# A change to a kernel

A Trainium2 kernel in Tile. Each change is traced through the code before it is run; then its result is given, and at the end why.

## The inputs

From the reference program:

~~~python
D_MODEL = 1024
BATCH = 1
SEQ = 512
DEPTH = 1
NSA_HEADS = 8
NSA_KV_GROUPS = 2
NSA_HEAD_DIM = 64
NSA_WIDTH = NSA_HEADS * NSA_HEAD_DIM
NSA_KV_WIDTH = NSA_KV_GROUPS * NSA_HEAD_DIM
CMP_LEN = 32
CMP_STRIDE = 16
CMP_HIDDEN = 256
SEL_BLOCK = 64
SEL_TOPN = 16
WINDOW = 512
Q_BLOCK = 128
ROPE_THETA = 500000.0
ROPE_DIM = NSA_HEAD_DIM // 4
RET_HEADS = 4
RET_QK_DIM = 128
RET_V_DIM = 256
RET_QK_WIDTH = RET_HEADS * RET_QK_DIM
RET_V_WIDTH = RET_HEADS * RET_V_DIM
RET_CHUNK = 128
RET_ROPE_BASE = 10000.0
RMS_EPS = 1e-6
GN_EPS = 1e-6
PROJ_SIZES = (
    NSA_WIDTH,
    NSA_KV_WIDTH,
    NSA_KV_WIDTH,
    NSA_KV_WIDTH,
    NSA_KV_WIDTH,
    NSA_KV_WIDTH,
    NSA_KV_WIDTH,
    NSA_HEADS * 3,
    NSA_WIDTH,
    RET_QK_WIDTH,
    RET_QK_WIDTH,
    RET_V_WIDTH,
    RET_V_WIDTH,
    D_MODEL,
    D_MODEL,
)
PROJ_TOTAL = sum(PROJ_SIZES)
kernel_name = "hybrid_nsa_retention_gated_block"
_drawn_inputs = setup_inputs
def setup_inputs(seed: int = 0) -> dict:
    key = jax.random.key(seed)
    ks = jax.random.split(key, 16)
    f32 = jnp.float32
    nrm = lambda k, shape, fan_in: jax.random.normal(k, shape, f32) * (fan_in ** -0.5)
    cmp_in = CMP_LEN * NSA_HEAD_DIM
    return {
        "x": jax.random.normal(ks[0], (BATCH, SEQ, D_MODEL), f32),
        "norm_pre": 1.0 + 0.05 * jax.random.normal(ks[1], (D_MODEL,), f32),
        "w_in": nrm(ks[2], (D_MODEL, PROJ_TOTAL), D_MODEL),
        "b_nsa_gate": 0.1 * jax.random.normal(ks[3], (NSA_HEADS * 3,), f32),
        "cmp_pe_k": 0.02 * jax.random.normal(ks[4], (CMP_LEN, NSA_HEAD_DIM), f32),
        "cmp_w1_k": nrm(ks[5], (cmp_in, CMP_HIDDEN), cmp_in),
        "cmp_w2_k": nrm(ks[6], (CMP_HIDDEN, NSA_HEAD_DIM), CMP_HIDDEN),
        "cmp_pe_v": 0.02 * jax.random.normal(ks[7], (CMP_LEN, NSA_HEAD_DIM), f32),
        "cmp_w1_v": nrm(ks[8], (cmp_in, CMP_HIDDEN), cmp_in),
        "cmp_w2_v": nrm(ks[9], (CMP_HIDDEN, NSA_HEAD_DIM), CMP_HIDDEN),
        "w_nsa_o": nrm(ks[10], (NSA_WIDTH, D_MODEL), NSA_WIDTH),
        "w_ret_o": nrm(ks[11], (RET_V_WIDTH, D_MODEL), RET_V_WIDTH),
        "w_out": nrm(ks[12], (D_MODEL, D_MODEL), D_MODEL),
        "norm_post": 1.0 + 0.05 * jax.random.normal(ks[13], (D_MODEL,), f32),
    }
def setup_inputs(seed=0):
    import zlib
    import numpy as np
    out = dict(_drawn_inputs(seed))
    spreads = {}
    factors = {'b_nsa_gate': 8.0, 'cmp_pe_k': 64.0, 'cmp_pe_v': 8.0}
    for name, (base, spread) in spreads.items():
        noise = np.random.default_rng([zlib.crc32(name.encode()), seed]).standard_normal(out[name].shape)
        drawn = base * np.exp(spread * noise) if base else spread * noise
        out[name] = __import__('jax').numpy.asarray(drawn.astype(out[name].dtype))
    for name, factor in factors.items():
        out[name] = (out[name] * factor).astype(out[name].dtype)
    return out
~~~

## The kernel

This version passes the check below. Parts that the changes do not touch are left out, as marked.

~~~python
from contextlib import ExitStack
import numpy as np
import concourse.bass as bass
import concourse.tile as tile
from concourse import mybir
from concourse._compat import with_exitstack
from concourse.masks import make_identity
FT = mybir.dt.float32
FR = mybir.dt.float32r
BF = mybir.dt.bfloat16
AF = mybir.ActivationFunctionType
OP = mybir.AluOpType
AX = mybir.AxisListType
PSUM = bass.MemoryType.PSUM
P = 128
SEQ, D = 512, 1024
NT = SEQ // P
KD = D // P
# ... lines 19 to 22 left out
NR, NW = 4, 9
# ... lines 24 to 26 left out
LAG, PE_LAG = 55.0, 60.0
TAIL = {"act": 110.0, "dve": 82.0, "pool": 45.0}
MARGIN = 50.0
MARGINS = {'att_cmp': 400.0, 'att_head': 100.0, 'att_out': 100.0, 'att_sum': 20.0, 'att_unit': 100.0, 'compress': 800.0, 'ga_split': 1000.0, 'gates': 1300.0, 'h_sums': 250.0, 'keep': 600.0, 'kept': 1300.0, 'qk_end': 400.0, 'ret': 0.0, 'ret_state': 150.0, 's_early': 1000.0, 's_late': 800.0, 'seven_end': 1000.0, 'split_lo': 100.0, 'splitter': 250.0, 'tail_a': 0.0, 'tail_c': 20.0, 'tail_m': 250.0, 'tail_o': 1300.0, 'tail_q': 20.0, 'tail_qk': 600.0, 'tail_yb': 250.0, 'tail_z': 20.0, 'x_split': 20.0, 'zr_end': 150.0}
# ... lines 31 to 44 left out
class Order:
# ... lines 46 to 52 left out
        self.after = 0.0
        self.cos, self.n = [], 0
        self.flags = set()
        self.made = {}
    def spawn(self, gen, prio):
        k = self.made[gen.__name__] = self.made.get(gen.__name__, -1) + 1
        self.cos.append([prio, self.n, 0.0, gen, NUDGES.get((gen.__name__, k), 0.0)])
        self.n += 1
    def need(self, *names):
        return lambda: all(n in self.flags for n in names)
    def pe(self, cost, r=0.0, after=0.0):
        cost += 0.0 if after else self.after
        self.after = after
# ... lines 66 to 69 left out
    def op(self, e, cost, r=0.0, port=False):
        self.eng[e] = self.begin(e, r, port) + cost + ISSUE
        if port:
            self.port = self.eng[e]
        return self.eng[e] + TAIL[e]
    def dma(self, nbytes, r=0.0, n=1):
        for _ in range(n):
# ... lines 77 to 79 left out
            self.flying.append(self.eng["dma"] + 910 + BESIDE * self.beside)
# ... lines 81 to 111 left out
class Ring:
    def __init__(self, items, lag=0.0):
        self.free, self.lag = [(0.0, x) for x in items], lag
    def get(self):
        while not self.free:
            yield lambda: bool(self.free)
        r, x = self.free.pop(0)
        yield r + self.lag
        return x
    def put(self, x, r=0.0):
        self.free.append((r, x))
@with_exitstack
def block_kernel(ctx: ExitStack, tc, x, xT, x0s, ws, small, w2s, norm_post, rope_r, dmask, out):
    nc = tc.nc
    V, S, G, T, DMA = nc.vector, nc.scalar, nc.gpsimd, nc.tensor, nc.sync
    nc.alloc_sbuf_tensor("room", [P, 58 * 256], FT)
    low, made = nc.sbuf_base - 58 * 1024, {}
    def words(kb, n, dt=FT):
        key = int(kb * 1024), n, dt
        if key not in made:
            made[key] = nc.alloc_sbuf_tensor_at(f"{'words' if dt == FT else 'shorts'}{key[0]}_{n}", [P, n], dt,
                                                offset=low + key[0])
        return made[key].ap()
    def short(a):
        kb, n = next(k[:2] for k, t in made.items() if t.name == a.tensor.name)
        return bass.AP(tensor=words(kb / 1024, n, FR).tensor, offset=a.offset, ap=a.ap)
    sp = ctx.enter_context(tc.tile_pool(name="small", bufs=1))
    cp = ctx.enter_context(tc.tile_pool(name="const", bufs=1))
    wp = ctx.enter_context(tc.tile_pool(name="wts", bufs=1))
# ... lines 141 to 144 left out
    ep = ctx.enter_context(tc.tile_pool(name="end", bufs=1))
    pp = ctx.enter_context(tc.tile_pool(name="ps", bufs=1, space=PSUM))
    ctx.enter_context(tc.manual_schedule())
    arena_r = bp.tile([P, 70 * 256], FR, name="arena_r")
    def at(kb, n, dt=FT):
        o = int(kb * 256)
        if dt == FR:
            return arena_r[:, o:o + n]
        assert o + n <= 42 * 256
        return words(kb, n)
# ... lines 155 to 157 left out
    ACC, PS, PT, PO = (Ring(b, PE_LAG) for b in (banks[0:2], banks[2:4], banks[4:6], banks[6:8]))
    od = Order()
# ... lines 160 to 176 left out
    def act(o, i, func=AF.Copy, r=0.0, **kw):
        S.activation(o, i, func, **kw)
        return od.op("act", act_ns(o, i, lazy(kw.get("bias"), kw.get("scale"))) + (95 if "accum_out" in kw else 0), r)
# ... lines 180 to 185 left out
    def tt(o, a, b, op, r=0.0, e="dve"):
        (V if e == "dve" else G).tensor_tensor(o, a, b, op=op)
        if op == OP.pow:
            return od.op(e, 300 + 164 * size(o), r, True)
        return od.op(e, (1.042 * size(o) + 69 + max(part(a, 93), part(b, 93))) if e == "dve" else (2.36 * size(o) + 77), r, e == "pool" or near(o, a, b))
# ... lines 191 to 205 left out
    def tr(ps, a, idn, r=0.0):
        if a.tensor.name.startswith("words"):
            ps, a, idn = ps.bitcast(FR), short(a), identr if idn is ident else identp
        T.transpose(ps, a, idn)
        return od.pe(86 if a.dtype == FR else 108, r, 45.0 if a.dtype == FR else 31.0)
# ... lines 211 to 214 left out
    def sub_split(lo, src, hi, r, e="dve"):
        return tt(lo, src, f(hi), OP.subtract, r, e)
# ... lines 217 to 220 left out
    identr = cp.tile([P, P], FR, name="identr")
    V.tensor_copy(identr, ident)
    maskp_ = cp.tile([P, 512], FT, name="maskp")
    identp = words(52, 128, FR)
    V.tensor_copy(identp.rearrange("p (l c) -> p l c", l=16), ident.rearrange("p (c l) -> p l c", l=16))
    nhalf = cp.tile([P, 4], FT, name="nhalf")
    G.memset(nhalf, -0.5)
    hTh = hp_.tile([P, KD, SEQ], FR, name="hTh")
    hTl = hp_.tile([P, KD, SEQ], FR, name="hTl")
    qT = [at(4 * t, 1024, FR).rearrange("p (h c) -> p h c", h=8) for t in range(NT)]
# ... lines 231 to 237 stand in the diff
    qk = [at(44 + 4 * t, 1024, FR).rearrange("p (s c) -> p s c", s=2) for t in range(NT)]
    qk_h = [at(44 + 4 * t, 512, FR) for t in range(NT)]
    qk_l = [at(46 + 4 * t, 512, FR) for t in range(NT)]
    gbh = at(0, 4096, FR).rearrange("p (k c) -> p k c", k=8)
    gbl = at(16, 4096, FR).rearrange("p (k c) -> p k c", k=8)
    VR = Ring([])
    Rh, Rl = at(40, 512, FR), at(42, 512, FR)
    AHL = Ring([(at(60 + 2 * i, 256, FR), at(61 + 2 * i, 256, FR)) for i in range(2)])
    KNHL = Ring([(at(64 + 2 * i, 256, FR), at(65 + 2 * i, 256, FR)) for i in range(2)])
    gah = at(44, 2048, FR).rearrange("p (j c) -> p j c", j=4)
    gal = words(0, 2048, FR).rearrange("p (j c) -> p j c", j=4)
    MO_H = [at((32 if i < 4 else 36) + 2 * i, 512, FR) for i in range(8)]
    MO_L = [at((60 if i < 4 else 44) + 2 * i, 512, FR) for i in range(8)]
# ... lines 251 to 262 stand in the diff
    kf = [at(38 + t, 256) for t in range(NT)]
    GB = Ring([at(16 + 2 * i, 512) for i in range(2)])
    AM = Ring([at(24 + i, 256) for i in range(2)])
    Rf = at(26, 512)
    sgw = [None, at(30, 2048)]
    sgs = [words(50 + 2 * i, 512) for i in range(4)] + [sgw[1][:, i * 512:(i + 1) * 512] for i in range(4)]
    V0, V1 = [maskp_, at(22, 512), sgs[2], sgs[3]], [sgs[0], sgs[1], maskp_, at(22, 512)]
    G1 = []
    SH = []
    def sum_tiles():
        v = [words(4 * i, 1024, FR) for i in range(2, 7)] + [at(o, 1024, FR) for o in (40, 52, 56)]
# ... lines 274 to 279 left out
    s02, s1, s3, s21 = (dp.tile([P, n + 16], FT, name=f"s{i}")[:, 0:n] for i, n in enumerate((2048, 1024, 1024, 1024)))
    stab = [s02[:, 0:1024], s1, s02[:, 1024:2048], s3]
    two = lambda a: a.rearrange("p (j n) -> p j n", j=2)
    hsums = [(two(s02), s21.unsqueeze(1).broadcast_to([P, 2, 1024])), (s1, stab[0]), (s3, s1)]
# ... lines 284 to 286 left out
    for pieces in stream_shape():
        if pieces == "seven":
# ... lines 289 to 297 left out
            svoff.append(off)
            off += 4 * P * 1024
            continue
        if pieces in ("vpair", "pair", "out"):
# ... lines 302 to 306 left out
            for n, q in enumerate((b11, t3, t2, t4, t1, b21, b22)):
                if pieces != "out" and n in (1, 2, 4, 6):
                    w = {1: 2, 2: 1, 4: 0, 6: 3}[n]
                    sload[len(loads)] = w + 20 * (pieces == "vpair")
                    loads.append((stab[w], [1024]))
# ... lines 312 to 314 left out
        loads.append((off, pieces))
        off += P * sum(pieces)
        if svoff and len(loads) == behind[0]:
            for w in (11, 12, 10, 13):
                sload[len(loads)] = w
                loads.append((stab[w - 10], [1024]))
# ... lines 321 to 326 left out
    seq = [(o, a, i >= 4) for s in (vsums, psums, sums, osums) for i, (o, a) in enumerate(s)]
    for i, h in zip((4, 7, 9), hsums):
        seq[i:i] = [(*h, True)]
    def add_sums(n):
        for _ in range(n):
            o, a, add = seq[issued[0]]
            if add:
                G.dma_start(o, a, accum_op=OP.add)
            else:
                G.dma_start(o, a)
            od.sums(od.op("pool", 1000.0), 6000.0 if add else 3500.0)
            issued[0] += 1
    def weight_sums():
        yield od.need("hq")
        G.tensor_copy(mark, last[0])
# ... lines 342 to 344 left out
        G.tensor_copy(mark, szn[:, 0, 0:1])
# ... lines 346 to 348 left out
    WC = [tuple(at(44, 4480, FR)[:, (2 * p + i) * 280:(2 * p + i + 1) * 280] for i in range(2)) for p in range(KD)]
# ... lines 350 to 352 left out
    def load_next():
        i = len(raws)
        if i < len(loads):
            raw = rp.tile([P, 1024], FT, name="raw", tag="raw", bufs=NR)
            o, c, r = loads[i][0], 0, parts[2 * (i - NR) + 1][2] if i >= NR else 0.0
            for j, n in enumerate(loads[i][1]):
# ... lines 359 to 367 left out
            raws.append((raw, e + (EARLY if 6 <= i < 16 else 0.0)))
            for fn in hook.get(i, ()):
                fn()
    SB = {w + v: (at(o, 1024, FR), at(o + 4, 1024, FR)) for w, o in ((2, 24), (1, 8), (0, 24), (3, 8)) for v in (0, 20)}
# ... lines 372 to 374 left out
    HO = [(at(o, 512, FR), at(o + 2, 512, FR)) for o in (62,)] + [(at(66, 512, FR), at(40, 512, FR)),
        (at(42, 512, FR), words(54, 512, FR))] + [(words(o, 512, FR), words(o + 2, 512, FR)) for o in (0, 4)]
    def used_up(r):
        done.append(r)
    nxt = [0]
    def splitter():
        for i, (_, pieces) in enumerate(loads):
            n = sum(pieces)
            for k in range(2):
# ... lines 384 to 400 left out
                src = raws[i][0][:, k * m:(k + 1) * m]
                if late >= 0:
                    hi, lo = at(4 * late, 512, FR), at(4 * late + 2, 512, FR)
                elif i in sload:
                    hi, lo = (a[:, k * 512:(k + 1) * 512] for a in SB[sload[i]])
                elif p >= 3 * KD and own:
                    hi, lo = HO[p - 3 * KD]
                elif own:
                    hi, lo = WC[p - KD]
                else:
                    hi = wp.tile([P, 512], FR, name="whi", tag="whi", bufs=NW)
                    lo = wp.tile([P, 512], FR, name="wlo", tag="wlo", bufs=NW)
                vh, vl = hi[:, :m], lo[:, :m]
                if sload.get(i, 0) % 10 == 1:
                    e = act(vh, src, r=r, scale=-1.0)
                elif p:
                    e = cp_any(vh, src, r)
                else:
                    V.tensor_copy(vh, src)
                    e = od.op("dve", copy_ns(vh, src), r, True)
                od.spawn(split_lo(p, hi, lo, src, vh, vl, e), rank(p))
                nxt[0] = p + 1
                yield
    def split_lo(p, hi, lo, src, vh, vl, r):
        yield lambda: rank(p)() == 0 or od.eng["dve"] <= od.now + SLACK
        yield r
        if sload.get(p // 2, 0) % 10 == 1:
            r = stt(vl, src, -1.0, f(vh), OP.mult, OP.subtract, r)
        else:
            r = sub_split(vl, src, vh, r)
        yield lambda: len(parts) == p
        parts.append((hi, lo, r))
# ... lines 433 to 438 left out
    class Block:
# ... lines 440 to 442 left out
        def views(self, kt):
            hi, lo, r = parts[self.base + kt]
            return hi[:, :self.n], lo[:, :self.n], r
        def ready(self, kt):
            i = self.base + kt
            wanted[0] = max(wanted[0], i)
            return parts[i][2] + PE_LAG if i < len(parts) else (lambda: i < len(parts))
    def nat(blk, t, n, last, lh=None, ll=None, c0=0, wait=None):
# ... lines 451 to 453 left out
        for kt in range(blk.nk):
# ... lines 455 to 458 left out
            wh, wl, r = blk.views(kt)
            c = slice(c0, c0 + n)
# ... lines 461 to 464 left out
    def tra(blk, j, last, mh, ml):
        ps = yield from ACC.get()
        for kt in range(blk.nk):
            yield blk.ready(kt)
            wh, wl, r = blk.views(kt)
            c = slice(j * P, (j + 1) * P)
# ... lines 471 to 477 left out
    x0 = words(50, KD + 256)
# ... lines 479 to 485 left out
    def load_xT(k):
        c0 = 0 if k else 256
        DMA.dma_start(xTf[k][:, c0:], xT[k * P:(k + 1) * P, c0:])
        xTr[k] = od.dma(P * (SEQ - c0) * 4)
# ... lines 490 to 499 left out
    def h_parts(k):
        return ((slice(0, 256), x0[:, KD:KD + 256]), (slice(256, 512), xTf[0][:, 256:512])) if k == 0 else ((slice(0, 512), xTf[k]),)
# ... lines 502 to 507 left out
    def signed(k, e):
# ... lines 509 to 516 left out
        c = slice(k % 4 * 256, k % 4 * 256 + 256)
# ... lines 518 to 526 left out
    def norms():
# ... lines 528 to 537 left out
        od.flags.add("rs")
        yield e + 20000.0
        ps = yield from PT.get()
        for t in range(NT):
            e = tr(ps[:, t * P:(t + 1) * P], rs3[:, 0, t:t + 1].broadcast_to([P, P]), ident, rsr[0])
# ... lines 543 to 546 left out
    def rs(t, i=0):
# ... lines 548 to 553 left out
    kc = cp.tile([P, 2, 2, 32], FR, name="kc")
    vcs = cp.tile([96, 2, 2, 64], FR, name="vcs")
    pes = [cst[:, NT * 32 + 24 + 16 * i:NT * 32 + 40 + 16 * i] for i in range(2)]
# ... lines 557 to 559 left out
    def dup(a, n=2):
        return a.unsqueeze(1).broadcast_to([P, n, a.shape[-1]])
    def rope16(v, t, shape, r, e="dve"):
# ... lines 563 to 566 left out
        def bc(a):
            c = a.shape[-1]
            for _ in shape:
                a = a.unsqueeze(1)
            return a.broadcast_to([P, *shape, c])
        ix = (slice(None),) * (1 + len(shape))
        lo, hi, al = ix + (slice(0, 8),), ix + (slice(8, 16),), ix + (slice(0, 16),)
        tt(t1, v[al], bc(ropen[:, t, 0:16]), OP.mult, r, e)
        tt(t2[lo], v[hi], bc(ropen[:, t, 16:24]), OP.mult, r, e)
        r = tt(t2[hi], v[lo], bc(ropen[:, t, 24:32]), OP.mult, r, e)
        return tt(v[al], t1, t2, OP.add, r, e)
    def doubled(kn, a, b, kd, r):
        n = (b - a) // 64
        V.tensor_copy(kd.rearrange("p (a r c) -> p a r c", a=n, r=2),
                      kn[:, a:b].rearrange("p (a c) -> p a c", c=64).unsqueeze(2).broadcast_to([P, n, 2, 64]))
        return od.op("dve", 0.53 * n * P + 70, r, True)
    def keysT(kd, off, br, t, r):
        ps = yield from PT.get()
        yield r + PE_LAG
# ... lines 586 to 589 left out
        sl = (slice(None), br, slice(None), slice(t * P, (t + 1) * P))
        e = act(kA[sl], v, r=e)
        yield e, "dve"
        e = sub_split(kB[sl], v, kA[sl], e)
        PT.put(ps, e)
        return e
    def vals(src, br, t, r):
        sv, b = src.rearrange("p (g c) -> p g c", g=2), VS[:, t, br, 0, 0, :]
        hi, lo = (bass.AP(tensor=b.tensor, offset=b.offset + o, ap=[list(b.ap[0]), [n, 2], [1, 64]]) for o, n in ((0, 192), (64, 64)))
        return sub_split(lo, sv, hi, act(hi, sv, r=r))
    def tail_a(t, ps, e, ring):
        yield od.need("const", "rs")
        kn = yield from NAT.get()
        yield max(e, constr["rope"], rsr[0]), "act"
        e = act(kn, ps, r=e, scale=rs(t))
# ... lines 605 to 608 left out
        kd = yield from KD6.get()
        e = doubled(kn, 0, 384, kd, e)
        ev = vals(kn[:, 384:512], 0, t, 0.0)
        NAT.put(kn, ev)
        yield e + HOLD
        yield from keysT(kd, 512, 0, t, e)
        pc = yield from PT.get()
        yield e + PE_LAG
# ... lines 617 to 632 stand in the diff
        kn = yield from NAT.get()
        yield e, "act"
        e = act(kn[:, 0:280], ps[:, 0:280], r=e, scale=rs(t))
        ACC.put(ps, e)
        yield e, "pool"
        tt(gate[:, t, :], kn[:, 256:280], bg, OP.add, e, "pool")
        e = rope16(kn[:, 0:128].rearrange("p (g c) -> p g c", g=2), t, (2,), e)
        kd = yield from KD2.get()
# ... lines 641 to 645 left out
        KD2.put(kd, e)
# ... lines 647 to 656 left out
        yield e, "dve"
        e = stt(szn[:, j, :], th, 1.0, szn[:, j, :], OP.add, OP.mult, e)
        NAT.put(th, e)
        zready[0] = zready[0] or e
        od.flags.add(f"Z{j}")
    def gates():
        yield od.need("C0", "C1", "C2", "C3")
        e = act(gate, gate, AF.Tanh, scale=0.5)
# ... lines 665 to 684 stand in the diff
            yield blk.ready(c)
# ... lines 686 to 692 stand in the diff
            used_up(e)
        od.spawn(compress(i, ph, e), 1)
    def compress(i, ph, e):
        yield e, "act"
        hs = at(32 + i, 256)
        hx = at(34 + 0.5 * i, 128).rearrange("p (k c) -> p k c", k=2)
        u = at(35 + 0.5 * i, 128).rearrange("p (k c) -> p k c", k=2)
        e = act(hs, ph[:, 0:256], r=e)
        ACC.put(ph, e)
        pt = yield from PT.get()
        yield e + PE_LAG
# ... lines 704 to 714 stand in the diff
        yield e, "act"
        e = act(u, u, AF.Tanh, scale=0.7978845608028654, r=e)
        yield e, "dve"
        e = stt(hx, u, 1.0, hx, OP.add, OP.mult, e)
        po = yield from PT.get()
        if i == 0:
            yield e + PE_LAG
            for k in range(2):
                e = mm(po[:, 0:64], w2[0][:, k].rearrange("p a b -> p (a b)"), hx[:, k, :], k == 0, k == 1, cost=109)
            yield e, "act"
            pv = po[:, 0:64].rearrange("p (g c) -> p g c", g=2)
            e = act(kc[:, :, 0, :], pv, scale=-0.5, r=e)
            yield e, "dve"
            e = stt(kc[:, :, 1, :], pv, -0.5, f(kc[:, :, 0, :]), OP.mult, OP.subtract, e)
        else:
            h3 = at(36, 256).rearrange("p (k g c) -> p k g c", k=2, g=2)
            for k in range(2):
                V.tensor_copy(h3[:, k].rearrange("p g (r c) -> p g r c", r=2),
                              hx[:, k].rearrange("p (g c) -> p g c", g=2).unsqueeze(2).broadcast_to([P, 2, 2, 32]))
                e = od.op("dve", 200, e)
            yield e + PE_LAG
            for g in range(2):
                for k in range(2):
                    e = mm(po[0:64, g * 64:(g + 1) * 64], h3[:, k, g, :], w2[1][:, k, 0, :], k == 0, k == 1, cost=109)
            yield e, "act"
            pg = po[0:64, 0:128].rearrange("p (g c) -> p g c", g=2)
            for g in range(2):
                vg = vcs[0:64, g, g, :]
                e = act(vg, pg[:, g], scale=0.5, r=e)
                e = stt(vcs[0:32, g, 1 - g, :], pg[0:32, g], 0.5, f(vg[0:32]), OP.mult, OP.subtract, e)
# ... lines 745 to 750 stand in the diff
        yield e, "act"
        e = act(qn, ps, r=e, scale=rs(t, 1))
        ACC.put(ps, e)
        yield e, "dve"
        e = rope16(qn.rearrange("p (h c) -> p h c", h=8), t, (8,), e)
        pt = yield from PT.get()
        yield e + PE_LAG
        for i in range(4):
            ep = tr(pt[:, i * P:(i + 1) * P], qn[:, i * P:(i + 1) * P], ident, e)
        e = ep
        NAT.put(qn, e)
        qp = qT[t].rearrange("p (i o) c -> p i o c", o=2)
        pv = pt.rearrange("p (i c) -> p i c", i=4)
        rows = (slice(0, 64), slice(64, P))
        yield e, "act"
        for o in range(2):
            eh = act(qp[rows[o], :, o, :], pv[rows[o]], r=e)
        yield eh, "dve"
        for o in range(2):
            ep = sub_split(qp[rows[1 - o], :, o, :], pv[rows[o]], qp[rows[o], :, o, :], eh)
        PT.put(pt, ep)
        qready[t] = ep
# ... lines 773 to 781 left out
    def att_cmp(t):
        yield od.need("cmp0", "cmp1", *([f"smc{t + 1}"] if t < NT - 1 else []))
        yield max(qready[t], cready[0], cready[1]) + PE_LAG
# ... lines 785 to 791 left out
        e = tt(sm, sv[:, :, 0, :], cmask[:, t, :].unsqueeze(1).broadcast_to([P, 8, 32]), OP.add, e)
# ... lines 793 to 795 left out
        V.tensor_reduce(mx, sm, axis=AX.X, op=OP.max)
        e = od.op("dve", 337, e, True)
        e = ts(mx, mx, -1.0e38, None, OP.max, r=e)
        e = tt(sm, sm, mx.unsqueeze(2).broadcast_to([P, 8, 32]), OP.subtract, e)
# ... lines 800 to 803 left out
        V.tensor_reduce(zc, sm, axis=AX.X, op=OP.add)
# ... lines 805 to 808 left out
        e = tt(s3, sm, zc.unsqueeze(2).broadcast_to([P, 8, 32]), OP.mult, e)
        for g in range(2):
            yield lambda: "po" in avs[t, g]
            pt = yield from PT.get()
            yield e + PE_LAG
            for j in range(4):
                ep = tr(pt[0:32, j * P:(j + 1) * P], s3[:, g * 4 + j, :], ident, e)
            if g == 1:
                SMC.put((sm, s3), ep)
            pc = yield from PC.get()
            yield ep, "act"
            ep = act(pc[0:32], pt[0:32], r=ep)
            yield ep, "dve"
            ep = sub_split(pc[32:64], pt[0:32], pc[0:32], ep)
            PT.put(pt, ep)
            yield ep + PE_LAG
            ep = av(t, g, vcs[:, g].rearrange("p s c -> p (s c)"), pc, ep)
            PC.put(pc, ep)
    def att_head(t, g, brs, j, slot, stat):
# ... lines 828 to 833 left out
        heads.append(e)
# ... lines 835 to 839 left out
        pv = Pj[:, 0:nb * L].rearrange("p (b c) -> p b c", b=nb)
        nm, z = (stat[:, i, j * nb:(j + 1) * nb] for i in range(2))
        for b in range(nb):
            V.tensor_tensor_reduce(pv[:, b, :], sv[:, b, :], maskp[:, 512 - L:512], 1.0, -NEG, OP.add, OP.min,
# ... lines 844 to 847 left out
        for b in range(nb):
            e = act(pv[:, b, :], pv[:, b, :], AF.Exp, r=e, bias=nm[:, b:b + 1], scale=-1.0, accum_out=z[:, b:b + 1])
        slot["pv"], slot["z"] = pv, e
    heads = []
    def att_block(t, g, br, b, kt, slots, lastblk):
        r = max(s["r"] for s in slots)
        yield lambda: "po" in avs[t, g]
        yield r + PE_LAG
        pt = yield from PT.get()
        for j in range(4):
            e = tr(pt[:, j * P:(j + 1) * P], slots[j]["pv"][:, b, kt * P:(kt + 1) * P], ident, r)
        if lastblk:
            for s in slots:
                PR.put(s["P"], e)
# ... lines 862 to 864 left out
        e = act(ph, pt, r=e)
        yield e, "dve"
        e = sub_split(pl, pt, ph, e)
        PT.put(pt, e)
        yield e + PE_LAG
# ... lines 870 to 873 left out
    def attention():
        for t in reversed(range(NT)):
# ... lines 876 to 882 left out
            for g in range(2):
                for brs in ([(0, 1)] if t <= 1 else [(0,), (1,)]):
                    slots = []
                    stat = sp.tile([P, 3, 4 * len(brs)], FT, name=f"stat{len(brs)}", tag=f"stat{len(brs)}", bufs=3)
                    for j in range(4):
                        s = {"P": (yield from PR.get())}
                        slots.append(s)
# ... lines 890 to 892 left out
    def att_unit(t, g, brs, slots, stat):
# ... lines 894 to 901 left out
        for b in range(nb):
            for j, s in enumerate(slots):
                pv, c = s["pv"][:, b, :], rz[:, j * nb + b:j * nb + b + 1]
                if max(od.eng["act"], e) + 0.833 * L + 186 - 400 < max(od.eng["dve"], e) + 0.521 * L + 130:
                    yield e, "act"
                    s["r"] = act(pv, pv, r=e, scale=c)
                else:
                    yield e, "dve"
                    s["r"] = ts(pv, pv, c, None, OP.mult, r=e)
        todo = [(br, b, kt) for b, br in enumerate(brs) for kt in range(t + 1)]
        for i, (br, b, kt) in enumerate(todo):
# ... lines 913 to 920 left out
    def att_sum(t, g, po):
# ... lines 922 to 924 left out
        m, o = slice(g * 64, g * 64 + 64), slice(64 - g * 64, 128 - g * 64)
# ... lines 926 to 936 left out
        if all(n in od.flags for n in ATT):
            DMA.dma_start(dm, dmask.rearrange("h p c -> p h c"))
            dmr.append(od.dma(P * 2048, a["e"]))
            for o in (32, 36):
                VR.put((at(o, 512, FR), at(o + 2, 512, FR)))
# ... lines 942 to 945 left out
    def tail_zr(hp, t, ps, e):
        yield od.need("C0", "C1", "C2", "C3", "cmp0", "cmp1", *(ATT if hp else ()))
        yield e, "act"
        e = act(zt[hp][t], ps, r=e, scale=rs(t))
# ... lines 950 to 958 left out
    def load_rtab(i, r):
        rtr[0] = od.dma(P * 2048, r)
        DMA.dma_start(rtab, rope_r[i // 4, i % 4 * P:(i % 4 + 1) * P, :])
    def tail_qk(hp, t, ps, e, ring=ACC):
# ... lines 963 to 965 left out
        pv = ps.rearrange("p (n r) -> p n r", r=2)
# ... lines 967 to 971 left out
        c = [tv[:, i].unsqueeze(2).broadcast_to([P, 256, 2]) for i in range(2)]
        e = stt(v1, pv, rs(t), c[0], OP.mult, OP.mult, e)
        yield e, "dve"
        e = stt(v2, pv, rs(t), c[1], OP.mult, OP.mult, e)
        if ring:
            ring.put(ps, e)
        if 4 * hp + t + 1 < 8:
            load_rtab(4 * hp + t + 1, e)
# ... lines 980 to 985 left out
        pt = yield from PT.get()
        yield e + PE_LAG
        act(kf[t], t1[:, 256:512], r=e)
        for a in range(4):
            e = tr(pt[:, a * P:(a + 1) * P], t1[:, a * P:(a + 1) * P], ident)
        NAT.put(t1, e)
        yield e, "act"
        e = act(qk_h[t], pt, r=e)
        yield e, "dve"
        e = sub_split(qk_l[t], pt, qk_h[t], e)
        PT.put(pt, e)
# ... lines 997 to 999 left out
    def vpair():
        blk = Block(36, 512)
        X, Q = [(yield from ACC.get())], []
        p1, p7, u1, fr, n_at = [], [], [], {}, (0, 6, 12, 16, 22, 26, 32)
        def quarter(i, j):
            def of(s, m):
                c = slice((1 - i) * 256 + m * P, (1 - i) * 256 + (m + 1) * P)
                return hTh[:, 4 * j + s, c], hTl[:, 4 * j + s, c]
            return of
        def summed(w):
            w += 20
            def of(s, m):
                c = slice(s * 256 + m * P, s * 256 + (m + 1) * P)
                return SB[w][0][:, c], SB[w][1][:, c]
            return of
        def kept(ps, dst, lst, e, need=ATT):
            yield od.need(*need)
            yield max(e, *spilled), "act"
            lst.append(act(dst, ps, r=max(e, *spilled)))
# ... lines 1019 to 1037 left out
        plan = ((X, quarter(0, 0), None), (Q, summed(2), 4), (X, summed(1), 10), (Q, quarter(1, 1), None),
                (X, summed(0), 20), (Q, quarter(0, 1), None), (X, summed(3), 30))
        first, last = (0, 1, 5), (3, 5, 6)
        for n, (ps, of, so) in enumerate(plan):
            if n >= 2:
# ... lines 1043 to 1049 left out
                yield r + PE_LAG
# ... lines 1051 to 1095 left out
    def pair():
        blk = Block(36, 512)
        X, Q = [(yield from ACC.get())], []
# ... lines 1099 to 1110 left out
        def kept(ps, dst, lst, e, need=()):
# ... lines 1112 to 1196 left out
    rr, dmr, qend = [0.0], [], [0.0] * NT
    def ret(hp, t, ps, e):
# ... lines 1199 to 1218 left out
        pv = pa.rearrange("p (a s c) -> p a s c", a=2, s=2)
# ... lines 1220 to 1271 left out
                st = sp.tile([P, 2, 3], FT, name="st", tag="st", bufs=4)
# ... lines 1273 to 1300 left out
        st = sp.tile([P, 2, 3], FT, name="st", tag="st", bufs=4)
# ... lines 1302 to 1319 left out
    def ret_end(hp, t, gb, e):
        pt = yield from PT.get()
# ... lines 1322 to 1347 left out
        rr[0] = sub_split(Rl, Rf, Rh, e)
# ... lines 1349 to 1396 left out
    def product(blk, n, mh, ml, wait):
        ps = yield from ACC.get()
        for p in range(2):
# ... lines 1400 to 1404 left out
            wh, wl, r = blk.views(2 * n + p)
            for k in range(2 * p, 2 * p + 2):
                for m in range(2):
                    c = slice(k % 2 * 256 + m * P, k % 2 * 256 + (m + 1) * P)
# ... lines 1409 to 1414 left out
    def seven(name, half, st, part):
        if part[0]:
            if not sblk:
                sblk.append(Block(8, 512))
# ... lines 1419 to 1421 left out
        lo, hi = slice(0, 4), slice(4, 8)
        h = lambda k, c: (hTh[:, k, c], hTl[:, k, c])
        ops = ((h(lo, slice(256, 512)), 0), (h(hi, slice(256, 512)), 0), (0, 2), (1, 4), (2, 6),
               (h(hi, slice(0, 256)), 0), (3, 8))
        st.update(off=4 * (name == "MB"), half=half)
# ... lines 1427 to 1431 left out
    def seven_end(st, n, ps, e):
# ... lines 1433 to 1448 left out
        def gate_of(i, j, b, r):
            c = slice((1 - i) * 256, (2 - i) * 256)
# ... lines 1451 to 1455 left out
            else:
                sg = [(G1[m][:, c].unsqueeze(1), v[:, m:m + 1, :], bv[:, m:m + 1, :]) for m in range(2)]
# ... lines 1458 to 1486 left out
        for g in sg:
            rv = rsrow[:, (1 - i) * 256:(2 - i) * 256].unsqueeze(1).broadcast_to([P, g.shape[1], 256])
# ... lines 1489 to 1502 left out
    def ga_split():
        es = []
        for j in range(4):
            yield od.need(f"qkend{j // 2}", *ATT)
            yield qend[j // 2], "act"
            es.append(act(gah[:, j, :], szn[:, j, :], r=qend[j // 2]))
        for j in (0, 2):
            yield max(es[j:j + 2]), "dve"
            gar[0] = sub_split(gal[:, j:j + 2, :], szn[:, j:j + 2, :], gah[:, j:j + 2, :], max(es))
# ... lines 1512 to 1533 left out
    RS = Ring([rsrow[:, 0:256], rsrow[:, 256:512]])
    sor = [[0.0] * 4 for _ in range(2)]
    def mo_split(k, a, n, r):
        e = act(MO_H[k][:, 0:n], a[:, 0:n], r=r)
        yield e, "dve"
        e = sub_split(MO_L[k][:, 0:n], a[:, 0:n], MO_H[k][:, 0:n], e)
        od.flags.add(f"mg{k}")
        return e
    def s_split(i, c, a, r):
        e = act(hTh[:, i, c], a, r=r)
        yield e, "dve"
        return sub_split(hTl[:, i, c], a, hTh[:, i, c], e)
    def s_early(s):
# ... lines 1547 to 1551 left out
        sor[0][s] = yield from s_split(2 * s + 1, slice(0, 256), t, e)
        RS.put(t, sor[0][s])
        od.flags.add(f"se{s}")
    def s_late(s, r):
# ... lines 1556 to 1561 left out
        sor[1][s] = yield from s_split(2 * s, slice(0, 512), t, e)
# ... lines 1563 to 1569 left out
        s4r[s] = e = yield from s_split(2 * s + 1, slice(256, 512), m0[:, 256:512], e)
# ... lines 1571 to 1580 left out
    def keep(ps, lst, e, dst=None):
# ... lines 1582 to 1587 left out
        lst.append((dst, e))
    def tail_o(t, i, ps, e, plus=None):
        hc = slice(i * 512, (i + 1) * 512)
        o = OT[t][:, hc]
        if plus:
# ... lines 1593 to 1597 left out
            src = o
        else:
            src = ps
        yield e, "act"
        ea = act(rsrow, src, AF.Square, r=e, scale=1.0 / 32.0, accum_out=ss2[:, t, i:i + 1])
        yield ea, "dve"
        if i:
            e = ts(ss2[:, t, 1:2], ss2[:, t, 1:2], ss2[:, t, 0:1], 4e-6, OP.add, OP.add, ea)
            r2 = sp.tile([P, 1], FT, name="rr", tag="rr", bufs=4)
            er = tt(r2, ss2[:, t, 1:2], nhalf[:, 0:1], OP.pow, e, "pool")
            od.flags.add(f"pow{t}")
        tt(o, src, XR[4][:, hc], OP.mult, ea)
# ... lines 1610 to 1620 left out
    def out_seven():
        blk = Block(28, 512)
        X = [(yield from PS.get()), (yield from PS.get())]
        Q = [(yield from PS.get()), (yield from PS.get())]
        Y, u1 = [], []
        def quarter(i, j):
            def of(s, m):
                c = slice(i * 256 + m * P, i * 256 + (m + 1) * P)
                return MO_H[4 * j + s][:, c], MO_L[4 * j + s][:, c]
            return of, lambda s: (f"mg{4 * j + s}", mor, 4 * j + s)
        def summed(w):
            def of(s, m):
                c = slice(w % 2 * 256 + m * P, w % 2 * 256 + (m + 1) * P)
                return hTh[:, 2 * s + w // 2, c], hTl[:, 2 * s + w // 2, c]
            return of, lambda s: (f"sl{s}", sor[1], s) if w < 2 else (f"se{s}", sor[0], s) if w == 2 else (f"s4{s}", s4r, s)
        plan = ((X, quarter(0, 0)), (Q, summed(2)), (X, summed(1)), (Q, quarter(1, 1)), (X, summed(0)),
                (Y, quarter(0, 1)), (X, summed(3)))
        first, last = (0, 1, 5), (3, 5, 6)
        for n, (ps, (of, src)) in enumerate(plan):
            if n == 5:
                for _ in range(2):
                    Y.append((yield from ACC.get()))
            if n in (2, 3, 4, 6):
# ... lines 1644 to 1650 left out
                yield r + PE_LAG
            for ms in ((0, 1),) if n < 6 else ((0,), (1,)):
                for s in range(4):
                    name, rd, k = src(s)
                    yield od.need(name)
                    yield rd[k] + PE_LAG
                    yield blk.ready(4 * n + s)
                    yield blk.ready(4 * n + s)
                    wh, wl, r = blk.views(4 * n + s)
                    for m in ms:
                        lh, ll = of(s, m)
                        for i, (a, b) in enumerate(((lh, wh), (ll, wh), (lh, wl))):
# ... lines 1663 to 1687 left out
    def masks():
        G.memset(maskp, 0.0)
        G.affine_select(out=maskp[:, 384:512], in_=maskp[:, 384:512], compare_op=OP.is_ge, fill=-NEG, base=0,
                        pattern=[[-1, P]], channel_multiplier=1)
        G.memset(cmask, 0.0)
        G.affine_select(out=cmask, in_=cmask, compare_op=OP.is_ge, fill=NEG, base=-31,
                        pattern=[[P, NT], [-16, 32]], channel_multiplier=1)
        for g in range(2):
            G.tensor_copy(vcs[:, g, 1 - g, :], maskp[0:96, 0:64])
# ... lines 1697 to 1707 stand in the diff
    def const_loads():
        DMA.dma_start(cst, small)
        constr["rope"] = od.dma(P * 736)
        DMA.dma_start(w2s_, w2s)
        od.dma(P * 2048)
        od.flags.add("const")
    constr = {}
    def main():
        blk = Block(8, 512)
        acc = []
        for ring in (PS, PS, PO, PO):
            acc.append((ring, (yield from ring.get())))
        for k in range(KD):
# ... lines 1721 to 1724 left out
            wh, wl, r = blk.views(k)
            for i, (lh, w) in enumerate(((hTh, wh), (hTl, wh), (hTh, wl))):
                for t in range(NT):
                    if i == 1 and t == 0:
                        yield od.need(f"h{k}")
                        yield hready[k] + PE_LAG
                    e = mm(acc[t][1], lh[:, k, t * P:(t + 1) * P], w, k + i == 0, k + i == KD + 1, r)
                    if k == KD - 1 and i == 2:
                        od.spawn(tail_a(t, acc[t][1], e, acc[t][0]), 1)
                yield
            used_up(e)
        blk = Block(8, 280)
# ... lines 1737 to 1744 stand in the diff
        for t in reversed(range(NT)):
            ps, e = yield from nat(blk, t, 512, t == 0)
            od.spawn(tail_q(t, ps, e), 1)
        for i in range(2):
            yield from hidden(i)
        for name, i in PLAN:
            if name in ("NO", "RO"):
                blk = Block(4 if name == "NO" else 8, 512)
                xh, xl = (gah, gal) if name == "NO" else (gbh, gbl)
                yield od.need(*(("ga",) if name == "NO" else RETA))
                yield (gar if name == "NO" else gbr)[0] + PE_LAG
# ... lines 1756 to 1801 left out
    od.now = 3000.0
# ... lines 1803 to 1809 left out
def _tables():
# ... lines 1811 to 1823 left out
    for h in range(4):
# ... lines 1825 to 1828 left out
        for si, tb in enumerate((c, s)):
# ... lines 1830 to 1841 left out
def stream(a):
    w_in, w_out = np.asarray(a["w_in"]), np.asarray(a["w_out"])
    cols = lambda c0, n=512: w_in[:, c0:c0 + n]
# ... lines 1845 to 1877 left out
def kernel(**inputs):
# ... lines 1879 to 1882 left out
    def add(name, a):
        a = np.ascontiguousarray(a)
        arrays[f"in_{name}_dram"] = a
        args.append(nc.dram_tensor(f"in_{name}_dram", a.shape, mybir.dt.from_np(a.dtype), kind="ExternalInput").ap())
# ... lines 1887 to 1892 left out
    pes = [np.asarray(inputs[f"cmp_pe_{n}"]).reshape(2, 16, 64).transpose(0, 2, 1).reshape(P, 16) for n in "kv"]
    add("small", np.concatenate([rope_n.reshape(NT, P, 32).transpose(1, 0, 2).reshape(P, NT * 32),
                                 np.tile(np.asarray(inputs["b_nsa_gate"]).reshape(1, 24), (P, 1)), *pes], axis=1))
# ... lines 1896 to 1900 left out
    args.append(nc.dram_tensor("out_0_dram", (SEQ, D), FT, kind="ExternalOutput").ap())
# ... lines 1902 to 1905 left out
~~~

## The check

Each version is built for the chip and then run in the instruction-level simulator with its race detector on. The run must end, and the outputs must be finite and agree with the reference within bounds. A version can fail by a data race, a semaphore race, a deadlock, NaN or inf, wrong values, a read of memory that it has not written, or a refusal by the build. The simulator fills memory that was never written with NaN and refuses most reads of bytes that still belong to an earlier tile. Tile gives a tile its slot at its first write; tiles of one tag take their slots in the order in which the code first writes them, while other ready work may be reordered; a deadlock over slots is found when the kernel is built. The race detector takes semaphore waits and drains, with what follows from them, as order. Queue order serves between TensorE's matmuls and transposes, except in the row-tile case below; on another engine it does not order a compute instruction's write after an earlier compute instruction's read, whatever the distance. It also counts as data races, when nothing orders them, two engines on one PSUM bank and 32-partition quadrant, reads included; two matmuls from different row tiles of one tiling mode into one bank and quadrant; and two Pool instructions in which different Q7 cores both read or both write the same 16 partitions, the cores being counted from each operand's start partition. A wait on an engine's compute instruction covers its earlier compute instructions. Most reads of SBUF or PSUM bytes last written under another tensor's name are refused, padding included.

## Change 1, to the kernel above

~~~diff
--- before.py
+++ after.py
@@ -231,7 +231,7 @@
     kA = at(16, 2048, FR).rearrange("p (b g c) -> p b g c", b=2, g=2)
     kB = at(24, 2048, FR).rearrange("p (b g c) -> p b g c", b=2, g=2)
     VS = at(32, 2048, FR).rearrange("p (t b g s c) -> p t b g s c", t=NT, b=2, g=2, s=2)
-    Xs = [at(44 + 8 * i, 2048, FR).rearrange("p (l s c) -> p l s c", l=16, s=2) for i in range(2)]
+    Xs = words(16, 4096, FR).rearrange("p (l g s c) -> p l g s c", l=16, g=4, s=2)
     PHL = Ring([at(o, 1024, FR) for o in (60, 64, 40)])
     pcz = at(68, 512, FR)
     PC = Ring([pcz[0:96]])
@@ -251,12 +251,10 @@
     xTf = [at(2 * k, SEQ) for k in range(KD)]
     xt = [at(o, D) for o in (16, 20, 32, 24)]
     szn = at(0, 2048).rearrange("p (j c) -> p j c", j=4)
-    Xk = at(24, 1024).rearrange("p (l g c) -> p l g c", l=16, g=2)
-    Xv = at(28, 1024).rearrange("p (l g c) -> p l g c", l=16, g=2)
     KD6 = Ring([at(32 + 3 * i, 768) for i in range(2)])
-    KD2 = Ring([at(16 + i, 256) for i in range(2)])
+    KD2 = Ring([words(56 + i, 256) for i in range(2)])
     NAT = Ring([words(42 + 2 * i, 512) for i in range(4)])
-    PR = Ring([at(8 + 2 * i, 512) for i in range(8)])
+    PR = Ring([at(8 + 2 * i, 512) for i in range(4)])
     SMC = Ring([(at(27, 256).rearrange("p (h c) -> p h c", h=8), at(24, 256).rearrange("p (h c) -> p h c", h=8))])
     rtab = at(28, 512)
     zt = [[at((8 if hp else 30) + 2 * t, 512) for t in range(NT)] for hp in range(2)]
@@ -617,16 +615,19 @@
         for i in range(4):
             ep = tr(pc[:, i * P:(i + 1) * P], kd[:, i * P:(i + 1) * P], identp, e)
         KD6.put(kd, ep)
-        yield ep, "dve"
-        for i, X in enumerate((Xk, Xv)):
-            src = pc[:, i * 256:(i + 1) * 256].rearrange("p (g l c) -> p g l c", g=2, l=16)
-            for hf in range(2):
-                rr = slice(hf * 64, hf * 64 + 64)
-                c0 = 8 * t - hf
-                lo = 1 if c0 < 0 else 0
-                o = X[rr, :, :, c0 + lo:c0 + 8].rearrange("p l g c -> p g l c")
-                ep = tt(o, src[rr, :, :, lo:8],
-                        pes[i][rr, :].unsqueeze(1).unsqueeze(3).broadcast_to([64, 2, 16, 8 - lo]), OP.add, ep)
+        views = []
+        for hf in range(2):
+            rr = slice(hf * 64, hf * 64 + 64)
+            c0 = 8 * t - hf
+            lo, n = (1 if c0 < 0 else 0), (7 if c0 == 24 else 8)
+            views.append((pc[rr].rearrange("p (g l c) -> p g l c", g=4, l=16)[:, :, :, lo:n],
+                          *(Xs[rr, :, :, i, c0 + lo:c0 + n].rearrange("p l g c -> p g l c") for i in range(2))))
+        for v, hi, lo in views:
+            yield ep, "act"
+            eh = act(hi, v, r=ep)
+            yield eh, "dve"
+            xr[0] = sub_split(lo, v, hi, eh)
+        ep = xr[0]
         PT.put(pc, ep)
         od.flags.add(f"A{t}")
     def tail_c(t, ps, e):
@@ -665,20 +666,10 @@
         yield e, "dve"
         ts(gate, gate, 0.25, 0.25, OP.mult, OP.add, e)
         od.flags.add("gate")
-    def x_split(i):
-        X, xs = (Xk, Xv)[i], Xs[i]
+    xr = [0.0]
+    def hidden(i):
         yield od.need("A0", "A1", "A2", "A3", "edges")
-        v = X.rearrange("p l g c -> p l (g c)")
-        e = act(xs[:, :, 0, :], v)
-        yield e, "dve"
-        xr[i] = sub_split(xs[:, :, 1, :], v, xs[:, :, 0, :], e)
-        od.flags.add(f"xs{i}")
-        if "xs0" in od.flags and "xs1" in od.flags:
-            load_rtab(0, max(xr))
-    xr = [0.0, 0.0]
-    def hidden(i):
-        yield od.need(f"xs{i}")
-        yield xr[i] + PE_LAG
+        yield xr[0] + PE_LAG
         blk = Block(8, 512)
         ph = yield from ACC.get()
         for c in range(8):
@@ -686,7 +677,7 @@
             yield blk.ready(c)
             hi, lo, r = blk.views(c)
             for l in range(2):
-                st = Xs[i][:, 2 * c + l].rearrange("p s c -> p (s c)")
+                st = Xs[:, 2 * c + l, 2 * i:2 * i + 2].rearrange("p g s c -> p (g s c)")
                 mm(ph[:, 0:256], st, hi[:, l * 256:(l + 1) * 256], c + l == 0, False, r)
                 e = mm(ph[:, 0:256], st, lo[:, l * 256:(l + 1) * 256], False, c + l == 8)
                 yield
@@ -704,11 +695,13 @@
         for k in range(2):
             e = tr(pt[:, k * P:(k + 1) * P], hs[:, k * P:(k + 1) * P], ident)
         yield e, "act"
-        pv = pt[:, 0:256].rearrange("p (k s c) -> p k s c", k=2, s=2)
-        e = act(u, pv[:, :, 0, :], r=e)
-        yield e, "dve"
-        e = tt(hx, pv[:, :, 1, :], u, OP.add, e)
+        pv = pt[:, 0:256].rearrange("p (k s c) -> p k s c", k=4, s=2)
+        u4, h4 = (a.rearrange("p k (g c) -> p (k g) c", g=2) for a in (u, hx))
+        e = act(u4, pv[:, :, 0, :], r=e)
+        yield e, "dve"
+        e = tt(u4, pv[:, :, 1, :], u4, OP.add, e)
         PT.put(pt, e)
+        e = tt(h4, u4, u4[:, :, 31:32].broadcast_to([P, 4, 32]), OP.add, e)
         e = tt(u, hx, hx, OP.mult, e)
         e = ts(u, u, 0.044715, 1.0, OP.mult, OP.add, e)
         e = tt(u, u, hx, OP.mult, e)
@@ -745,6 +738,10 @@
         PT.put(po, e)
         cready[i] = e
         od.flags.add(f"cmp{i}")
+        if i:
+            load_rtab(0, e)
+            for k in range(4):
+                PR.put(at(16 + 2 * k, 512), e)
     cready = [0.0, 0.0]
     def tail_q(t, ps, e):
         qn = yield from NAT.get()
@@ -1697,11 +1694,15 @@
             G.tensor_copy(vcs[64:96, g, g, :], maskp[64:96, 0:64])
             G.tensor_copy(pcz[64:96, g * 256:(g + 1) * 256], maskp[64:96, 0:256])
     def edges():
-        yield od.need("rs")
+        yield od.need("rs", "const")
         yield rsr[0] + 200.0
-        for X in (Xk, Xv):
-            G.memset(X[64:128, :, :, 31:32], 0.0)
-            od.op("pool", 65)
+        for i in range(2):
+            hi, lo = (Xs[:, :, 2 * i:2 * i + 2, k, 31].rearrange("p l g -> p g l") for k in range(2))
+            v = pes[i].unsqueeze(1).broadcast_to([P, 2, 16])
+            yield constr["rope"], "act"
+            e = act(hi, v, r=constr["rope"])
+            yield e, "dve"
+            xr[0] = max(xr[0], sub_split(lo, v, hi, e))
         G.tensor_copy(gpk, gp)
         od.op("pool", 80)
         od.flags.add("edges")
@@ -1737,8 +1738,6 @@
         for t in range(NT):
             ps, e = yield from nat(blk, t, 280, t == NT - 1)
             od.spawn(tail_c(t, ps, e), 1)
-        for i in range(2):
-            od.spawn(x_split(i), 2)
         od.spawn(gates(), 2)
         blk = Block(8, 512)
         od.spawn(attention(), 3)
~~~

### Trace

1. The hunks in diff order.
 - Xs: two arena tensors (44..60 KB) become one `words(16, 4096, FR)`, room bytes 16..32 KB, layout l16, g4, s2, c32.
 - Xk and Xv go. KD2 moves to `words(56 + i, 256)`. PR starts with 4 slots instead of 8.
 - tail_a: PSUM bank `pc` is split straight into Xs, with no position add.
 - x_split goes, with its flags `xs0` and `xs1` and its `load_rtab(0, ...)`. hidden waits on the A flags and `edges`.
 - hidden: the stationary slice is now ordered (g s c).
 - compress: u4 and h4 views, plus one add of column 31.
 - compress end: `load_rtab(0, e)` and four `PR.put(at(16 + 2 * k, 512), e)`.
 - edges: column 31 receives the position values. main: the x_split spawn goes.

2. Shape and space. 16·4·2·32 = 4096 words = 16 KB, so bytes 16..32 of the 58 KB room. `words(57, 256)` ends at 58. Nothing is added to SBUF.

3. Who holds room 16..32 before Xs? `xt` lies at 16, 20, 32 and 24, and xTf ends at 16. The norms read xt, and `od.flags.add("rs")` stands before the transposes of `rs3`, which already holds the statistics of all t. tail_a opens with `od.need("const", "rs")` and edges now needs the same two. Each new write is emitted after the statistics, and Tile orders it behind those reads.

4. Trips of tail_a. t=0, hf=0: c0=0, lo=0, n=8, columns 0..7. t=0, hf=1: c0=-1, lo=1, n=8, columns 0..6. t=2, hf=0: 16..23; hf=1: 15..22. t=3, hf=0: c0=24, n=7, columns 24..30. t=3, hf=1: c0=23, n=8, columns 23..30. Both halves cover 0..30 exactly and never touch 31. The view `pc[rr]` has shape [64, 4, 16, n-lo]; the destination `Xs[rr, :, :, i, ...]` is [64, 16, 4, n-lo], rearranged to match. The old code took block 2i+g of pc, and the new g4 index is that same number. The name `lo` is rebound only in the second loop, after the slices are built.

5. Are these operands legal? ScalarE and VectorE may both read PSUM, and each instruction has only one PSUM input (`sub_split` takes v from PSUM and f(hi) from SBUF). Each has three free dims, as the removed `tt` had. All operands start in the same partition, 0 or 64. While VectorE reads rows 0..63, ScalarE may read rows 64..127 of the bank. Those are different quadrants, which the Trainium skill's PSUM page says may be accessed together, and Tile serializes same-bank pairs anyway.

6. Column 31. edges writes `Xs[:, :, 2 * i:2 * i + 2, k, 31]` as [P, 2, 16] for k=0 (hi) and k=1 (lo), from `pes[i]` broadcast over g. The source lives in `cst`, loaded by const_loads before the flag `const`. All 128 partitions are written, so columns 0..31 are complete on both halves. hidden waits for A0..A3 and `edges`, so no unwritten byte is read.

7. The matmul. `Xs[:, 2 * c + l, 2 * i:2 * i + 2]` is [P, 2, 2, 32] with steps 64, 32, 1, merging to 128 contiguous columns. For c=0, l=0 it is l index 0; for c=3, l=1 it is 7; for c=7, l=1 it is 15. The stop condition c+l==8 is first met at c=7, l=1. Output rows are ordered (g, s, c).

8. compress. `pt[:, 0:256]` is (k g s c), and the view with k=4, s=2 gives (k g), s, c=32. u4 merges k (step 64) and g (step 32) into 4 rows of 32. The hi part goes to u4 and the lo part is added in place on an identical pattern. `h4 = u4 + u4[:, :, 31:32]` adds Σ pe·W1 to every column. Linearity makes columns 0..30 equal to (k+pe)·W1, which the old code computed. `pes` is (half, d) by l, the same row order as the weights. hx and u are separate half-KB tiles.

9. Column 31 of h4 is twice the position term. Does it leak? It was not a valid block before either: cmask uses 128t + p - 16c - 31 ≥ 0, and for t=3, p=127, c=31 that gives -16. It is always masked. Its values are finite (pe_k has a spread near 1.28), so its probability of 0 times a finite value is 0. Closed.

10. Precision. Position and data are now split separately into hi and lo, each pair multiplied by both weight parts, and summed in fp32. Nothing is dropped. The result differs only in rounding.

11. KD2 at 56..58. identp ends at 52.5, x0 at 51.03, NAT at 50, and HO's `words(54, 512)` at 56. sgs[3] is 56..58, used through V0 in the retention part; tail_c's doubled keys are read by transposes long before. `short` finds the name words57344_256 and makes its FR twin. The declarations left out cannot be checked.

12. PR. The first slots 8..16 KB do not touch Xs. The other four, at 16..24, enter the ring in compress(1), which is spawned after the last matmul of hidden(1); hidden(0) is earlier in main. All Xs reads are therefore emitted before any such slot is written. SMC at 24 and 27 is used by att_cmp, which needs cmp0 and cmp1. zt[0] from 30 is written in tail_zr, which needs both too.

13. Can four PR slots deadlock attention? One unit takes four slots, `for j in range(4)`, and the last att_block returns them. compress waits on ACC and PT buffers, not on PR. Even an attention unit that needed cmp1 would find compress(1) able to finish. No cycle appears in the printed lines.

14. rtab at 28..30 overlaps Xs. The load now comes after hidden(1), so it does not overwrite live Xs. Is it still issued before the first read? Formerly x_split issued it before both hidden calls had passed, hence before any PLAN item. Now it is issued in compress(1), which runs beside PLAN. tail_zr waits on the cmp flags, but the opening waits of tail_qk are left out, as is PLAN. If a tail_qk were emitted before compress(1) ended, it would read old Xs bytes. compress(1) is a short chain of transposes, small vector operations and four small matmuls, whereas a projection tile with 512 columns takes about 24 large matmuls. Nothing printed shows the reversed order.

15. Removed flags. `xs0` and `xs1` appear in no other printed line. The MARGINS key 'x_split' is only a table entry. `xr[0]` is written by tail_a and edges and read by hidden; xr[1] no longer occurs.

16. Weighing. Indices, algebra, first writes and overlaps close. The riskiest new access is the first read of rtab after the moved load. Its waits are unseen, so a read of another tensor's bytes remains possible but is not shown. The riskiest printed reuse, PR slots over Xs, closes with `od.spawn(compress(i, ph, e), 1)` after the last matmul of hidden. The forecast is a pass.

Verdict before the run: it passes the check (chance of passing: 75 in 100).

### Result

The version passed the check.

## Why change 1 passed

A near version read memory that it had not written, or went out of bounds:

~~~text
RuntimeError: Attempt to read data for sbuf tensor words51200_264_179 (id: 66) accessed memory that's potentially conflicting with
  - words51200_256_125 (line 132, id: 33)
~~~

From that version to this one:

~~~diff
--- before.py
+++ after.py
@@ -253,5 +253,5 @@
     szn = at(0, 2048).rearrange("p (j c) -> p j c", j=4)
     KD6 = Ring([at(32 + 3 * i, 768) for i in range(2)])
-    KD2 = Ring([words(50 + i, 256) for i in range(2)])
+    KD2 = Ring([words(56 + i, 256) for i in range(2)])
     NAT = Ring([words(42 + 2 * i, 512) for i in range(4)])
     PR = Ring([at(8 + 2 * i, 512) for i in range(4)])
~~~

The move of `Xs` to `words(16, 4096, FR)` takes room bytes 16 to 32 KB. The old `KD2` slots, `at(16 + i, 256)`, lay at 16 to 18 KB inside it, so `tail_c` needed another place for its doubled keys while `Xs` fills. The easiest way to break this is to choose bytes that another name still needs.

The near version chose `words(50 + i, 256)`, 50 to 52 KB. `x0 = words(50, KD + 256)` is 264 words, 1056 bytes, from 51200. Slot 0 covers its first 1024 bytes and slot 1 its last 32. The message names this pair: a read of `words51200_264_179` met bytes of `words51200_256_125`. So `x0` was still to be read when the slot had been written. Which read it was stands in left-out lines; likely one of the later uses of `x0`.

`KD2 = Ring([words(56 + i, 256) for i in range(2)])` keeps the change right: 56 to 58 KB is clear of `Xs`, `NAT` (42 to 50), `x0` and `identp` (52 to 52.5). Its printed overlap, `sgs[3]`, did not conflict in the passing run. Before the change, `at(16 + i, 256)` kept the slots clear of `x0`. The rule, that most reads of bytes last written under another tensor's name are refused, comes from the stated check and the message.

On a chip. No chip run of this version is shown, and a pass in the simulator leaves that open.

The trace in hindsight. The forecast was right. Step 11 decided it: it set `KD2` at 56 to 58 KB against `x0`, ending at 51.03, and the other holders. Step 13 is false in one detail: `compress` waits on `PT` only, and it returns `ph` with `ACC.put(ph, e)`; it is `hidden` that takes the `ACC` buffer. Its conclusion, that `compress` does not wait on `PR`, stands. The trace did not rank this as the riskiest choice; it named the `rtab` load and the `PR` slots instead. Step 14 rested on left-out waits and a guess about durations, and step 11's "long before" for `sgs[3]` also rested on unseen lines. In the simulator, the pass settles both doubts, the moved `load_rtab(0, e)` and the reuse of 56 to 58 KB, along with the four-slot `PR` start. No second fault was named.

To carry over. When a relayout pushes a small scratch ring onto new fixed bytes, list every named tensor on those bytes, including short ones such as `x0`, and check that its last read precedes the ring's first write, or that its first write follows the ring's last read.
